# A change to a kernel

A Trainium2 kernel in Tile. Each change is traced through the code before it is run; then its result is given, and at the end why.

## The inputs

From the reference program:

~~~python
D_MODEL = 1024
BATCH = 1
SEQ = 1024
DEPTH = 1
HEAD_DIM = 64
A_Q_HEADS = 6
A_KV_HEADS = 2
A_WINDOW = 128
A_BLOCK = 128
S5_GROUP = 16
S5_CHANNELS = 256
S5_GROUPS = S5_CHANNELS // S5_GROUP
S5_STATE = 64
S5_MIN_NEG = -1e-4
C_Q_HEADS = 6
C_KV_HEADS = 2
N_BRANCH = 3
CMP_BLOCK = 32
CMP_STRIDE = 16
CMP_HIDDEN = 256
SEL_BLOCK = 64
SEL_TOPK = 16
SEL_QCHUNK = 64
C_WINDOW = 512
C_BLOCK = 128
FORCE_BONUS = 1e4
A_WIDTH = A_Q_HEADS * HEAD_DIM
A_KV_WIDTH = A_KV_HEADS * HEAD_DIM
C_WIDTH = C_Q_HEADS * HEAD_DIM
C_KV_WIDTH = C_KV_HEADS * HEAD_DIM
MIX_WIDTH = A_WIDTH + S5_CHANNELS + C_WIDTH
IN_SPLITS = (A_WIDTH, A_KV_WIDTH, A_KV_WIDTH, S5_CHANNELS, C_WIDTH,
             N_BRANCH * C_KV_WIDTH, N_BRANCH * C_KV_WIDTH, C_Q_HEADS * N_BRANCH)
IN_WIDTH = sum(IN_SPLITS)
D_FF = 4 * D_MODEL
NEG_INF = -1e30
kernel_name = "hymba_swa_s5_nsa_hybrid"
~~~

The reference program's inputs, by name, type and shape:

~~~text
x: float32 [1, 1024, 1024]
c: float32 [1, 1024]
norm1_g: float32 [1, 1024]
norm2_g: float32 [1, 1024]
w_ada: float32 [1, 1024, 6144]
b_ada: float32 [1, 6144]
w_in: float32 [1, 1024, 2066]
a_q_gain: float32 [1, 64]
a_k_gain: float32 [1, 64]
a_sinks: float32 [1, 6]
s5_a_re: float32 [1, 16, 64]
s5_a_im: float32 [1, 16, 64]
s5_log_step: float32 [1, 16]
s5_b_re: float32 [1, 16, 64, 16]
s5_b_im: float32 [1, 16, 64, 16]
s5_c_re: float32 [1, 16, 16, 64]
s5_c_im: float32 [1, 16, 16, 64]
s5_d: float32 [1, 256]
s5_w_glu: float32 [1, 256, 256]
s5_b_glu: float32 [1, 256]
c_q_gain: float32 [1, 64]
c_k_gain: float32 [1, 3, 64]
cmp_pe: float32 [1, 2, 32, 64]
cmp_w1: float32 [1, 2, 2048, 256]
cmp_b1: float32 [1, 2, 256]
cmp_w2: float32 [1, 2, 256, 64]
cmp_b2: float32 [1, 2, 64]
out_norm_g: float32 [1, 1024]
w_out: float32 [1, 1024, 1024]
w_ff1: float32 [1, 1024, 4096]
w_ff2: float32 [1, 4096, 1024]
~~~

## The kernel

This version passes the check below. Parts that the changes do not touch are left out, as marked.

~~~python
import math
from contextlib import ExitStack
import concourse.bass as bass
import concourse.tile as tile
from concourse import mybir
from concourse._compat import with_exitstack
F32 = mybir.dt.float32
F32R = mybir.dt.float32r
I32 = mybir.dt.int32
AF = mybir.ActivationFunctionType
ALU = mybir.AluOpType
AX = mybir.AxisListType
PSUM = bass.MemoryType.PSUM
S = 1024
D = 1024
DFF = 4096
NT = 8
KD = 8
NF = DFF // 128
NEG = -1e30
EPS = 1e-6
GELU_C = math.sqrt(2.0 / math.pi)
RND = 12582912.0
MAGIC = 0x5F3759DF - (3 << 23) - (1 << 31)
WGROUPS = (("su", 256), ("aq", 384), ("akv", 256), ("cq", 402), ("cmp", 256), ("ck", 256), ("cv", 256))
SLOTS = dict(k=(1088, 4), b=(1040, 41), r=(804, 2), s=(384, 6))
SMALL = 1240
def r32(ap):
    return ap.bitcast(F32R)
@with_exitstack
def trunk(ctx: ExitStack, tc: tile.TileContext, I, out, tap=lambda name, ap: None, upto=99):
    nc = tc.nc
    pinned = [()]
    class Queue:
        def __init__(self, name, engine):
            self.name, self.engine = name, engine
        def __getattr__(self, op):
            f = getattr(self.engine, op)
            def call(*a, **k):
                ins = f(*a, **k)
                if self.name in pinned[0]:
                    tc.keep_in_program_order(ins)
                return ins
            return call
    V, G, A, PE = (Queue(n, e) for n, e in (("V", nc.vector), ("G", nc.gpsimd), ("A", nc.scalar), ("P", nc.tensor)))
    sb = ctx.enter_context(tc.tile_pool(name="sb", bufs=1))
    pp = ctx.enter_context(tc.tile_pool(name="pp", bufs=1, space=PSUM))
    dr = ctx.enter_context(tc.tile_pool(name="dr", bufs=1, space=bass.MemoryType.DRAM))
    made = [0]
    def page(n, tag="b"):
        assert n <= SLOTS[tag][0]
        made[0] += 1
        return sb.tile([128, n], F32, name=f"{tag}{made[0]}", tag=tag, bufs=SLOTS[tag][1])
    pairs = [pp.tile([128, 1024], F32, name=f"pp{i}") for i in range(2)]
    sg = [pp.tile([128, 512], F32, name=f"ps{i}") for i in range(4)]
    sAB = [p[:, 0:512] for p in pairs]
    small = sb.tile([128, SMALL], F32, name="small")
    small_at = [0]
    def cols(n):
        a = small_at[0]
        small_at[0] += n
        assert small_at[0] <= SMALL
        return small[:, a:a + n]
    def split_lo(eng, lo, src, hi):
        eng.tensor_tensor(out=r32(lo), in0=src, in1=hi, op=ALU.subtract)
    def copy_hi(hi, src, scale=1.0):
        A.activation(out=r32(hi), in_=src, func=AF.Copy, scale=scale)
    def ts(o, a, s, op, s2=None, op2=None, eng=V):
        if op2 is None:
            eng.tensor_scalar(out=o, in0=a, scalar1=s, scalar2=None, op0=op)
        else:
            eng.tensor_scalar(out=o, in0=a, scalar1=s, scalar2=s2, op0=op, op1=op2)
    def tt(o, a, b, op, eng=V):
        eng.tensor_tensor(out=o, in0=a, in1=b, op=op)
    def stt(o, a, s, b, op, op2, eng=V):
        eng.scalar_tensor_tensor(out=o, in0=a, scalar=s, in1=b, op0=op, op1=op2)
    def mm3(o, lh, ll, rh, rl, start, stop):
        PE.matmul(out=o, lhsT=r32(lh), rhs=r32(rh), start=start, stop=False)
        PE.matmul(out=o, lhsT=r32(lh), rhs=r32(rl), start=False, stop=False)
        PE.matmul(out=o, lhsT=r32(ll), rhs=r32(rh), start=False, stop=stop)
    def gelu2(dst, x, w):
        A.activation(out=w, in_=x, func=AF.Square)
        ts(w, w, 0.044715, ALU.mult, 1.0, ALU.add)
        tt(w, w, x, ALU.mult)
        A.activation(out=w, in_=w, func=AF.Tanh, scale=GELU_C)
        if dst is not None:
            stt(dst, w, 1.0, x, ALU.add, ALU.mult)
    c8, c8u, vec = page(128, "s")[0:8], page(128, "s")[0:8], page(128, "s")[0:110]
    X = [page(1024) for _ in range(NT)]
    slab_of = {}
    def load_slab(j):
        slab_of[j] = [page(1024), page(1024)]
        for v in range(2):
            nc.sync.dma_start(out=slab_of[j][v], in_=I["ada1"][j, v])
    def load_x(i):
        nc.sync.dma_start(out=X[i], in_=I["x"][0, i * 128:i * 128 + 128, :])
# ... lines 97 to 103 left out
    wide = sb.tile([128, 240], F32, name="wide")
    G.memset(wide, 0.0)
    G.affine_select(out=wide, in_=wide, pattern=[[-1, 240]], compare_op=ALU.not_equal, fill=1.0,
                    base=0, channel_multiplier=1)
    ident = wide[:, 0:128]
    ones = sb.tile([128, 128], F32, name="ones")
# ... lines 110 to 112 left out
    def rstd_pool(dst, ss, n, width):
        ts(dst, ss, 1.0 / width, ALU.mult, EPS, ALU.add, eng=G)
        tt(dst, dst, mhalf.to_broadcast([128, n]), ALU.pow, eng=G)
    def rstd_newton(y, ss, t, width):
        ts(ss, ss, 1.0 / width, ALU.mult, EPS, ALU.add)
        ts(y.bitcast(I32), ss.bitcast(I32), 1, ALU.logical_shift_right)
        ts(y.bitcast(I32), y.bitcast(I32), -1, ALU.mult, MAGIC, ALU.add)
        for f in (64.0, 16.0, 4.0):
            tt(t, y, y, ALU.mult)
            stt(t, t, f, ss, ALU.mult, ALU.mult)
            stt(y, t, -3.0, y, ALU.add, ALU.mult)
    A.activation(out=c8u, in_=c8, func=AF.Tanh, scale=0.5)
# ... lines 125 to 127 left out
    A.activation(out=cT, in_=sg[2][:, 0:8], func=AF.Copy, scale=0.5)
    PE.transpose(sg[2][:, 128:238], vec, ident[0:110, 0:110])
    VT = cols(110)
    V.tensor_copy(out=VT, in_=sg[2][:, 128:238])
# ... lines 132 to 134 left out
    gqA, gqC = cols(1), cols(1)
# ... lines 136 to 139 left out
    at = 0
# ... lines 141 to 161 left out
        A.activation(out=page(1024, "k"), in_=X[i], func=AF.Square, accum_out=ss1[:, i:i + 1])
# ... lines 163 to 166 left out
    s1, sh1 = cols(8), cols(8)
    for j in range(KD):
# ... lines 169 to 172 left out
        wh, wl = wpair[j % 2]
        s0, w = slab_of[j]
        a = page(128, "s")
        ts(a, s0[:, 0:128], cT[:, 0:1], ALU.mult, 1.0, ALU.mult)
        for k in range(1, KD):
            stt(a, s0[:, k * 128:k * 128 + 128], cT[:, k:k + 1], a, ALU.mult, ALU.add)
        w3 = w.rearrange("p (k c) -> p k c", k=KD)
        tt(w3, w3, cT.rearrange("p (k o) -> p k o", o=1).to_broadcast([128, KD, 128]), ALU.mult, G)
        for m in (512, 256, 128):
            tt(w[:, 0:m], w[:, 0:m], w[:, m:2 * m], ALU.add, G)
        for v, a_, dst in ((0, a, s1), (1, w[:, 0:128], sh1)):
            pc = sg[2][:, 256 + 16 * v + j:257 + 16 * v + j]
            PE.matmul(out=pc, lhsT=a_, rhs=ones[:, 0:1], start=True, stop=True)
            if v == 0:
                ts(dst[:, j:j + 1], pc, bsc1[:, j:j + 1], ALU.add, n1g[:, j:j + 1], ALU.mult)
            else:
                ts(dst[:, j:j + 1], pc, VT[:, 16 + j:17 + j], ALU.add)
        hf = page(1024, "k")
        for half in range(2):
            b = sg[half]
            for i in range(4):
                PE.transpose(b[:, i * 128:i * 128 + 128], X[half * 4 + i][:, j * 128:j * 128 + 128], ident)
            A.activation(out=hf[:, half * 512:half * 512 + 512], in_=b, func=AF.Identity,
                         scale=s1[:, j:j + 1], bias=sh1[:, j:j + 1])
        V.tensor_copy(out=r32(hTh[j]), in_=hf)
        split_lo(V, hTl[j], hf, hTh[j])
        for t in range(NT):
            o = pairs[t // 4][:, (t % 4) * 256:(t % 4) * 256 + 256]
            mm3(o, hTh[j][:, t::8], hTl[j][:, t::8], wh, wl, j == 0 and t % 2 == 0, j == KD - 1 and t % 2 == 1)
    tap("s1", s1)
    tap("sh1", sh1)
    s5c, wgb = page(896), page(1024)
    dB, bgB = s5c[:, 0:256], s5c[:, 256:512]
    wgh, wgl = wgb[:, 0:512], wgb[:, 512:1024]
    CTr, CTn = s5c[:, 512:640], s5c[:, 640:768]
    Pf = s5c[:, 768:896].rearrange("q (i ri gp) -> q i ri gp", i=8, ri=2)
    prow = page(128, "s")[0:24]
    nc.sync.dma_start(out=prow, in_=I["s5r"])
    BB = page(512)
# ... lines 212 to 219 left out
    split_lo(G, wgl, wgr, wgh)
    PE.transpose(sg[3][:, 0:24], prow, ident[0:24, 0:24])
    PE.transpose(sg[3][:, 128:256], crow[:, 0:128], ident)
    PE.transpose(sg[3][:, 256:384], crow[:, 128:256], ident)
    prm = cols(24)
    V.tensor_copy(out=prm, in_=sg[3][:, 0:24])
    V.tensor_copy(out=CTr, in_=sg[3][:, 128:256])
    ts(CTn, sg[3][:, 256:384], -1.0, ALU.mult)
    def exp_full(o, a, k, r, bits):
        ts(r, a, -88.0, ALU.max, 88.7, ALU.min)
        ts(k, r, 1.4426950408889634, ALU.mult, RND, ALU.add)
        ts(k, k, RND, ALU.subtract)
# ... lines 232 to 234 left out
        V.tensor_copy(out=bits.bitcast(I32), in_=k)
# ... lines 236 to 255 left out
    A.activation(out=sn, in_=ph, func=AF.Sin)
    A.activation(out=cs, in_=ph, func=AF.Sin, scale=0.5)
# ... lines 258 to 261 left out
    def cmul(eng, o, a, b, w1, w2):
        m = a.shape[1]
        v1 = w1[:, 0:m * 16].rearrange("q (m ri gp) -> q m ri gp", m=m, ri=2)
        v2 = w2[:, 0:m * 16].rearrange("q (m ri gp) -> q m ri gp", m=m, ri=2)
        bc = lambda x: x.rearrange("q (m ri gp) -> q m ri gp", m=1, ri=1).to_broadcast([128, m, 2, 8])
        tt(v1, a, bc(b[:, 0, :]), ALU.mult, eng)
        tt(v2, a, bc(b[:, 1, :]), ALU.mult, eng)
        tt(o[:, :, 0, :], v1[:, :, 0, :], v2[:, :, 1, :], ALU.subtract, eng)
        tt(o[:, :, 1, :], v1[:, :, 1, :], v2[:, :, 0, :], ALU.add, eng)
# ... lines 271 to 278 left out
        G.tensor_copy(out=Pf[:, i], in_=Pr[:, 7 - i])
# ... lines 280 to 284 left out
    V.reciprocal(out=den, in_=den)
# ... lines 286 to 301 left out
    AB = [page(1024), page(1024)]
    ABv = [x.rearrange("q (gp c) -> q gp c", gp=8) for x in AB]
    w4 = lambda b: b.rearrange("q (gp r p) -> q gp r p", gp=8, r=8)
    def outer(eng, o, w, pa, xa, pb, xb, op):
        pw = lambda x: x.rearrange("q r (gp o) -> q gp r o", o=1).to_broadcast([128, 8, 8, 16])
        xw = lambda x: x.rearrange("q gp (o p) -> q gp o p", o=1).to_broadcast([128, 8, 8, 16])
        tt(w4(o), pw(pa), xw(xa), ALU.mult, eng)
        tt(w4(w), pw(pb), xw(xb), ALU.mult, eng)
        tt(o, o, w, op, eng)
# ... lines 311 to 313 left out
    aq_d = dr.tile([S, 384], F32, name="aq_d")
    cq_d = dr.tile([S, 384], F32, name="cq_d")
    mixB_d = dr.tile([128, 4096], F32, name="mixB_d")
    rqA, rqC = cols(48), cols(48)
    tq1, tq2 = cols(48), cols(48)
    rkA, rkC = cols(16), cols(32)
    gates = cols(144)
# ... lines 321 to 323 left out
    G.affine_select(out=rowok, in_=rowok, pattern=[[0, 1]], compare_op=ALU.is_ge, fill=0.0, base=-31,
                    channel_multiplier=1)
    def heads(x, n):
        return x.rearrange("p (h d) -> p h d", h=n)
    def head_ss(dst, ps, n):
        s = page(384, "s")[:, 0:n * 64]
        A.activation(out=s, in_=ps, func=AF.Square)
        V.tensor_reduce(out=dst, in_=heads(s, n), axis=AX.X, op=ALU.add)
    def load_group(name):
        return [c for kk in range(KD // 2) for c in load_w(name, kk)]
    def project(w, n, evac):
        for t in range(NT):
            o = sg[t % 2][:, 0:n]
            for k in range(KD):
                mm3(o, hTh[k][:, t * 128:t * 128 + 128], hTl[k][:, t * 128:t * 128 + 128],
                    w[k][0], w[k][1], k == 0, k == KD - 1)
            evac(t, o)
    def evac_q(dram, r, gate=False):
        def f(t, o):
            s = page(384, "s")
            A.activation(out=s, in_=o[:, 0:384], func=AF.Copy)
            nc.sync.dma_start(out=dram[t * 128:t * 128 + 128, :], in_=s)
            head_ss(r[:, t * 6:t * 6 + 6], o[:, 0:384], 6)
            if gate:
                A.activation(out=gat[:, t], in_=o[:, 384:402], func=AF.Tanh, scale=0.5)
        return f
    def kstack(src, gain, dst):
        for half in range(2):
            b = sg[2 + half]
            for i in range(4):
                PE.transpose(b[:, i * 128:i * 128 + 128], src(half * 4 + i), ident)
            for kv in range(2):
                pr = slice(kv * 64, kv * 64 + 64)
                po = slice(64 - kv * 64, 128 - kv * 64)
                d = dst(kv)[:, half * 512:half * 512 + 512]
                A.activation(out=r32(d[pr]), in_=b[pr], func=AF.Identity, scale=gain[pr])
                stt(r32(d[po]), b[pr], gain[pr], d[pr], ALU.mult, ALU.subtract)
    def vstack(dst, src):
        sv = src.rearrange("p (kv d) -> p kv d", kv=2)
        dv = dst.rearrange("p (kv x d) -> p kv x d", kv=2, x=2)
        for kv in range(2):
            A.activation(out=r32(dv[:, kv, kv]), in_=sv[:, kv], func=AF.Copy)
            tt(r32(dv[:, kv, 1 - kv]), sv[:, kv], dv[:, kv, kv], ALU.subtract)
    def knorm(raw, r, n):
        tt(raw, raw, r.rearrange("p (t h o) -> p t h o", t=8, o=1).to_broadcast([128, 8, n, 64]), ALU.mult)
    def newton_in_place(r, n):
        V.tensor_copy(out=tq2[:, 0:n], in_=r)
        rstd_newton(r, tq2[:, 0:n], tq1[:, 0:n], 64)
# ... lines 372 to 374 left out
        for half in range(2):
# ... lines 376 to 386 left out
    def group_aq(w):
        project(w, 384, evac_q(aq_d, rqA))
        newton_in_place(rqA, 48)
    def group_akv(w):
        VA = [page(1024) for _ in range(2)]
        kraw = page(1024)
        krv = kraw.rearrange("p (t c) -> p t c", t=8)
        def evac(t, o):
            A.activation(out=krv[:, t], in_=o[:, 0:128], func=AF.Copy)
            head_ss(rkA[:, t * 2:t * 2 + 2], o[:, 0:128], 2)
            vstack(VA[t // 4][:, t % 4 * 256:t % 4 * 256 + 256], o[:, 128:256])
# ... lines 398 to 400 left out
        KA = [page(1024) for _ in range(2)]
        kstack(lambda t: krv[:, t], VT[:, 73:74], lambda kv: KA[kv])
        return KA, VA
    def group_cq(w):
        project(w, 402, evac_q(cq_d, rqC, True))
        newton_in_place(rqC, 48)
        ts(gates, gates, 0.5, ALU.mult, 0.5, ALU.add)
        g0 = gat.rearrange("p t (h b) -> p t h b", b=3)[:, 0, :, 0]
        ts(g0, g0, rowok, ALU.mult)
    def raw_pair():
        r = [page(1024) for _ in range(2)]
        return r, lambda t: r[t // 4][:, t % 4 * 256:t % 4 * 256 + 256]
    def group_cmp(w):
        both, raw = raw_pair()
        project(w, 256, lambda t, o: A.activation(out=raw(t), in_=o, func=AF.Copy))
        T2 = [page(1040) for _ in range(2)]
        for i in range(2):
            to_t2(lambda t: raw(t)[:, i * 128:i * 128 + 128], T2[i])
        return T2
    def group_ck(w):
        both, raw = raw_pair()
        def evac(t, o):
            A.activation(out=raw(t), in_=o, func=AF.Copy)
            head_ss(rkC[:, t * 4:t * 4 + 4], o, 4)
# ... lines 425 to 433 left out
    def group_cv(w):
        VC = [[page(1024) for _ in range(2)] for _ in range(2)]
        def evac(t, o):
            for br in range(2):
                vstack(VC[br][t // 4][:, t % 4 * 256:t % 4 * 256 + 256], o[:, br * 128:br * 128 + 128])
        project(w, 256, evac)
        return VC
    def s5_main():
# ... lines 442 to 447 left out
        W = [[page(1024) for _ in range(2)] for _ in range(2)]
# ... lines 449 to 451 left out
        Y = [page(1024) for _ in range(2)]
# ... lines 453 to 508 left out
    def s5_readout_table():
        CA = [page(1024), page(1024)]
        wc = page(1024)
        cv3 = lambda x: x.rearrange("q (gp p) -> q gp p", gp=8)
        pf = lambda ri: Pf[:, :, ri, :]
        outer(G, CA[0], wc, pf(0), cv3(CTr), pf(1), cv3(CTn), ALU.add)
        outer(G, CA[1], wc, pf(0), cv3(CTn), pf(1), cv3(CTr), ALU.subtract)
        return CA
    def s5_rotation_table():
        uw = cols(32).rearrange("q (t ri gp) -> q t ri gp", t=2, ri=2)
        ucw1, ucw2 = cols(16), cols(16)
        G.tensor_copy(out=uw[:, 0, 0, :], in_=cs)
        G.tensor_copy(out=uw[:, 0, 1, :], in_=sn)
        T = [page(1024), page(1024)]
# ... lines 523 to 546 left out
        MG = page(1024)
# ... lines 548 to 551 left out
    def s5_carry(Sj, T, MG):
# ... lines 553 to 558 left out
        t1, t2 = page(1024, "k"), page(1024, "k")
# ... lines 560 to 565 left out
        V.tensor_tensor_scan(out=qi, data0=MG, data1=zi, initial=0.0, op0=ALU.mult, op1=ALU.add)
        tt(t1, qi, Ti, ALU.mult, G)
        V.tensor_tensor_scan(out=qr, data0=MG, data1=zr, initial=0.0, op0=ALU.mult, op1=ALU.add)
# ... lines 569 to 576 left out
        H = []
# ... lines 578 to 583 left out
    def s5_readout(Y, CA, H):
        BD = [[page(1024) for _ in range(2)] for _ in range(2)]
# ... lines 586 to 697 left out
        A.activation(out=hT2, in_=b[:, 0:256], func=AF.Copy, scale=0.5)
# ... lines 699 to 727 left out
    mod_d = dr.tile([4, 1024], F32, name="mod_d")
    def ada2(v):
        a = page(1024)
        for k in range(KD):
            sl = page(1024)
            nc.sync.dma_start(out=sl, in_=wada[k * 128:k * 128 + 128, v * D:v * D + D])
            if k == 0:
                ts(a, sl, cT[:, 0:1], ALU.mult, 1.0, ALU.mult, eng=G)
            else:
                ts(sl, sl, cT[:, k:k + 1], ALU.mult, 1.0, ALU.mult, eng=G)
                tt(a, a, sl, ALU.add, G)
        r = page(1024)[0:1]
        nc.sync.dma_start(out=r, in_=I["rowv"][:, 1158 + (v - 2) * D:1158 + (v - 1) * D])
        for h in range(2):
            c = slice(h * 512, h * 512 + 512)
            PE.matmul(out=sg[3][0:1], lhsT=ones[:, 0:1], rhs=a[:, c], start=True, stop=True)
            tt(r[:, c], sg[3][0:1], r[:, c], ALU.add)
        if v == 4:
            g = page(1024)[0:1]
            nc.sync.dma_start(out=g, in_=I["rowv"][:, 5254:6278])
            stt(r, r, 1.0, g, ALU.add, ALU.mult)
        nc.sync.dma_start(out=mod_d[v - 2:v - 1, :], in_=r)
    def mod_row(dst, v):
        nc.sync.dma_start(out=dst, in_=mod_d[v - 2:v - 1, :].to_broadcast([128, 1024]))
    T, MG = s5_rotation_table()
# ... lines 753 to 756 left out
    H = s5_carry(Sj, T, MG)
    CA = s5_readout_table()
    KA, VA = group_akv(w)
# ... lines 760 to 767 left out
    KC = [page(1088, "k") for _ in range(4)]
    Ksel, Kwin = KC[0:2], KC[2:4]
    cmc, Vcb = page(896), page(256)
    b1B = cmc[:, 0:512].rearrange("p (i n) -> p i n", i=2)
# ... lines 772 to 774 left out
    nc.sync.dma_start(out=cmc[:, 640:896], in_=I["cw2"])
    Vcmp = [Vcb[:, i * 128:i * 128 + 128] for i in range(2)]
    ssk, rsk = cols(1), cols(1)
    compress(0, T2[0])
    ada2(3)
    group_ck(w)
    w = load_group("cv")
    compress(1, T2[1])
    ada2(4)
    VC = group_cv(w)
    ada2(5)
    for kv in range(2):
        tap(f"KA{kv}", KA[kv])
        tap(f"Ksel{kv}", Ksel[kv])
        tap(f"Kwin{kv}", Kwin[kv])
        tap(f"Vcmp{kv}", Vcmp[kv][0:64])
    tap("gates", gates)
    tap("rqA", rqA)
    tap("rqC", rqC)
    if upto <= 3:
        return
    mS, mWA, mCb = page(1024), page(896), page(512)
    mW, mA = mWA[:, 0:640], mWA[:, 640:896]
    for m in (mS, mWA, mCb):
        G.memset(m, 0.0)
    def causal(ap):
        G.affine_select(out=ap, in_=ap, pattern=[[-1, 128]], compare_op=ALU.is_ge, fill=NEG, base=0,
                        channel_multiplier=1)
    def far(ap):
        G.affine_select(out=ap, in_=ap, pattern=[[1, 128]], compare_op=ALU.is_gt, fill=NEG, base=0,
                        channel_multiplier=-1)
    far(mA[:, 0:128])
# ... lines 807 to 810 left out
    G.affine_select(out=mCb.rearrange("p (n c) -> p n c", n=8), in_=mCb.rearrange("p (n c) -> p n c", n=8),
                    pattern=[[128, 8], [-16, 64]], compare_op=ALU.is_ge, fill=NEG, base=-31, channel_multiplier=1)
    nsink = cols(6)
    nc.sync.dma_start(out=nsink, in_=I["rowv"][:, 1152:1158].to_broadcast([128, 6]))
    ts(nsink, nsink, -1.0, ALU.mult)
    WO = {}
    def load_wo(f, ga1B):
        raw = page(1024)
        nc.sync.dma_start(out=raw, in_=I["wo"][f])
        stt(raw, raw, VT[:, 64 + f:65 + f], ga1B, ALU.mult, ALU.mult)
        h, l = page(1024), page(1024)
        copy_hi(h, raw)
        split_lo(V, l, raw, h)
        WO[f] = (h, l)
    s_i, t_i, s_n = [0], [0], [0]
    sm8 = cols(160)
    def spair():
        s_i[0] += 1
        return pairs[s_i[0] % 2]
    def tbank():
        t_i[0] += 1
        return sg[t_i[0] % 3]
    def smalls():
        s_n[0] += 1
        a = (s_n[0] % 8) * 20
        return sm8[:, a:a + 20]
    def merge(*lanes):
        todo = []
        for i, (steps, a, b) in enumerate(lanes):
            for j, s in enumerate(steps):
                todo.append((a + (b - a) * (j + 0.5) / len(steps), i, j, s))
        for _, _, _, s in sorted(todo, key=lambda x: x[:3]):
            s()
    def q_steps(u, n, kv, dram, r, gcol):
        def load():
            raw = page(384, "s")
            nc.sync.dma_start(out=raw, in_=dram[n * 128:n * 128 + 128, :])
            q_raw[gcol is gqA, n] = raw
        def scale():
            qd = page(384, "s")
            c0 = n * 6 + kv * 3
            four = lambda x: x.to_broadcast([128, 3, 2, 64])
            tt(qd.rearrange("p (h o d) -> p h o d", h=3, o=2),
               four(q_raw[gcol is gqA, n][:, kv * 192:kv * 192 + 192].rearrange("p (h o d) -> p h o d", h=3, o=1)),
               four(r[:, c0:c0 + 3].rearrange("p (h o d) -> p h o d", o=1, d=1)), ALU.mult, G)
            u.append(qd)
        def turn():
            qd = u.pop()
            b = tbank()
            for g in range(3):
                PE.transpose(b[:, g * 128:g * 128 + 128], qd[:, g * 128:g * 128 + 128], ident)
            q = page(768)
            A.activation(out=r32(q[:, 0:384]), in_=b[:, 0:384], func=AF.Identity, scale=gcol)
            stt(r32(q[:, 384:768]), b[:, 0:384], gcol, q[:, 0:384], ALU.mult, ALU.subtract)
            u.append(q)
        return ([load] if kv == 0 else []) + [scale], [turn]
    def scores(S_, off, u, g, K, k0, w):
        done = 0
        while done < w:
            a = off + done
            m = min(w - done, 512 - a % 512)
            for p_ in range(2):
                PE.matmul(out=S_[:, a:a + m], lhsT=r32(u[:, p_ * 384 + g * 128:p_ * 384 + g * 128 + 128]),
                          rhs=r32(K[:, k0 + done:k0 + done + m]), start=(p_ == 0), stop=(p_ == 1))
            done += m
    def mask_max(S_, m, acc):
        V.tensor_tensor_reduce(out=S_, in0=S_, in1=m, scale=-1.0, scalar=1e30, op0=ALU.add, op1=ALU.min, accum_out=acc)
    def pv_steps(parts, o, first, last):
        got = []
        def turn(i):
            pf_, vs, nk = parts[i]
            b = tbank()
            for g in range(3):
                PE.transpose(b[0:nk, g * 128:g * 128 + 128], pf_(g), ident)
            u = page(768)
            copy_hi(u[0:nk, 0:384], b[0:nk, 0:384])
            split_lo(V, u[0:nk, 384:768], b[0:nk, 0:384], u[0:nk, 0:384])
            got.append(u)
        def mult(i):
            _, vs, nk = parts[i]
            for p_ in range(2):
                PE.matmul(out=o, lhsT=r32(vs[0:nk, :]), rhs=r32(got[i][0:nk, p_ * 384:p_ * 384 + 384]),
                          start=(first and i == 0 and p_ == 0), stop=(last and i == len(parts) - 1 and p_ == 1))
        def step(i):
            if i < len(parts):
                turn(i)
            if i >= LAG:
                mult(i - LAG)
        return [lambda i=i: step(i) for i in range(len(parts) + LAG)]
    def combine(dst, o, kv):
        mine, other = slice(kv * 64, kv * 64 + 64), slice(64 - kv * 64, 128 - kv * 64)
        t = page(384, "s")
        A.activation(out=t[mine], in_=o[other], func=AF.Copy)
        tt(dst[mine], o[mine], t[mine], ALU.add)
    def finish_steps(st, o):
        def parts():
            u = page(768)
            copy_hi(u[:, 0:384], o)
            split_lo(V, u[:, 384:768], o, u[:, 0:384])
            t = page(384, "s")
            A.activation(out=t, in_=o, func=AF.Square)
            st.append((u, t))
        def norm():
            u, t = st.pop()
            z = tbank()[:, 0:1]
            for g in range(3):
                PE.matmul(out=z, lhsT=t[:, g * 128:g * 128 + 128], rhs=ones[:, 0:1], start=(g == 0), stop=(g == 2))
            sm = smalls()
            V.tensor_copy(out=sm[:, 0:1], in_=z)
            rstd_pool(sm[:, 1:2], sm[:, 0:1], 1, 384)
            st.append(lambda i: (u[:, i * 128:i * 128 + 128], u[:, 384 + i * 128:512 + i * 128]))
            st.append(sm[:, 1:2])
        return [parts, norm]
    def proj_steps(n, fs, st):
        def half(dh):
            o = tbank()
            c = slice(dh * 512, dh * 512 + 512)
            for i, f in enumerate(fs):
                h, l = st[0](i)
                mm3(o, h, l, WO[f][0][:, c], WO[f][1][:, c], i == 0, i == len(fs) - 1)
            if st[1] is None:
                tt(x2[n][:, c], o, x2[n][:, c], ALU.add)
            else:
                stt(x2[n][:, c], o, st[1], x2[n][:, c], ALU.mult, ALU.add)
        return [lambda: half(0), lambda: half(1)]
    def a_soft(n, kv, u, parts):
        S_ = spair()
        sm = smalls()
        nm, l, es = sm[:, 0:3], sm[:, 3:6], sm[:, 6:9]
        c0, w, k0 = (0, 256, (n - 1) * 128) if n else (128, 128, 0)
        P = []
        for kb in ([n - 1, n] if n else [0]):
            c = 128 * (kb - n + 1)
            parts.append((lambda g, c=c: P[0][:, g * 256 + c:g * 256 + c + 128],
                          VA[kb // 4][:, kb % 4 * 256 + kv * 128:kb % 4 * 256 + kv * 128 + 128], 128))
        def mult():
            for g in range(3):
                scores(S_, g * 256 + c0, u[0], g, KA[kv], k0, w)
        def top():
            for g in range(3):
                a = g * 256 + c0
                mask_max(S_[:, a:a + w], mA[:, c0:256], nm[:, g:g + 1])
            ns = nsink[:, kv * 3:kv * 3 + 3]
            tt(nm, nm, ns, ALU.min)
            tt(es, nm, ns, ALU.subtract)
        def expo():
            P.append(page(768))
            for g in range(3):
                a = g * 256 + c0
                A.activation(out=P[0][:, a:a + w], in_=S_[:, a:a + w], func=AF.Exp, scale=-1.0, bias=nm[:, g:g + 1],
                             accum_out=l[:, g:g + 1])
            A.activation(out=es, in_=es, func=AF.Exp)
            tt(l, l, es, ALU.add)
            V.reciprocal(out=l, in_=l)
            for g in range(3):
                a = g * 256 + c0
                ts(P[0][:, a:a + w], P[0][:, a:a + w], l[:, g:g + 1], ALU.mult, 1.0, ALU.mult, eng=G)
        return [mult, top, expo]
    def c_soft(n, kv, br, u, parts):
        tail = n == NT - 1
        K = (Ksel if br == 1 else Kwin)[kv]
        k0 = 0 if br == 1 else max(0, n - 4) * 128
        w = 128 * (n + 1) if br == 1 else 128 * min(n + 1, 5)
        has_c = (br == 2) == tail
        W_ = w + (64 if has_c else 0)
        off = 0 if W_ <= 512 else 512 - W_ // 2
        key0 = (0 if has_c else 64) if br == 1 else k0
        at = 64 if (has_c and br == 1) else 0
        segs = [(br, at, w, mS[:, 1024 - w:1024] if br == 1 else mW[:, 640 - w:640])]
        if has_c:
            segs.append((0, 0 if br == 1 else w, 64, mCb[:, n * 64:n * 64 + 64]))
        sm = smalls()
        nm, l = sm[:, 0:9], sm[:, 9:18]
        gv = gat[:, n, kv * 9:kv * 9 + 9]
        Pts, Ss = [], []
        for b_, a, m, _ in segs:
            for kk in range(0, m, 128):
                if b_ == 0:
                    vs = Vcmp[kv]
                else:
                    kb = (k0 + kk) // 128
                    vs = VC[br - 1][kb // 4][:, kb % 4 * 256 + kv * 128:kb % 4 * 256 + kv * 128 + 128]
                nk = min(128, m - kk)
                parts.append((lambda g, a=a + kk, nk=nk: Pts[g][:, a:a + nk], vs, nk))
        def mult(g):
            Ss.append(spair())
            scores(Ss[g], off, u[0], g, K, key0, W_)
            for b_, a, m, mk in segs:
                i = g * 3 + b_
                mask_max(Ss[g][:, off + a:off + a + m], mk, nm[:, i:i + 1])
        def expo(g):
            Pt = page(W_)
            Pts.append(Pt)
            for b_, a, m, mk in segs:
                i = g * 3 + b_
                A.activation(out=Pt[:, a:a + m], in_=Ss[g][:, off + a:off + a + m], func=AF.Exp, scale=-1.0,
                             bias=nm[:, i:i + 1], accum_out=l[:, i:i + 1])
        def norm(g):
            i0, i1 = g * 3 + min(x[0] for x in segs), g * 3 + max(x[0] for x in segs) + 1
            if len(segs) == 2 and br == 2:
                i1, st = g * 3 + 3, 2
            else:
                st = 1
            lv = l[:, i0:i1:st]
            V.reciprocal(out=lv, in_=lv)
            tt(lv, lv, gv[:, i0:i1:st], ALU.mult)
            for b_, a, m, _ in segs:
                i = g * 3 + b_
                ts(Pts[g][:, a:a + m], Pts[g][:, a:a + m], l[:, i:i + 1], ALU.mult, 1.0, ALU.mult, eng=G)
        return [lambda: mult(0), lambda: (mult(1), expo(0)), lambda: (norm(0), mult(2), expo(1)),
                lambda: (norm(1), expo(2)), lambda: norm(2)]
    LAG = 2
    PIN = "PVA"
    q_raw, o_of = {}, {}
    ga1B = page(1024)
    mod_row(ga1B, 2)
    x2 = [page(1024) for _ in range(NT)]
    for t in range(NT):
        nc.sync.dma_start(out=x2[t], in_=I["x"][0, t * 128:t * 128 + 128, :])
    for f in range(5):
        load_wo(f, ga1B)
    h2h = [None, None]
    h2l = [None, None]
    ss2, rs2 = cols(8), cols(8)
    sB = {}
    def norm2_steps(t):
        hf = t // 4
        hold = []
        def scale():
            if h2h[hf] is None:
                if not sB:
                    sB[3], sB[4] = page(1024), page(1024)
                    mod_row(sB[3], 3)
                    mod_row(sB[4], 4)
                h2h[hf] = [page(1024) for _ in range(4)]
                h2l[hf] = [page(1024) for _ in range(4)]
            h = page(1024)
            A.activation(out=h, in_=x2[t], func=AF.Square, accum_out=ss2[:, t:t + 1])
            rstd_pool(rs2[:, t:t + 1], ss2[:, t:t + 1], 1, D)
            stt(h, x2[t], rs2[:, t:t + 1], sB[4], ALU.mult, ALU.mult)
            tt(h, h, sB[3], ALU.add)
            hold.append(h)
        def turn(q4):
            b = tbank()
            for e in range(2):
                k = q4 * 2 + e
                PE.transpose(b[:, e * 128:e * 128 + 128], hold[0][:, k * 128:k * 128 + 128], ident)
            c = t % 4 * 128
            hh, hl = (x[hf][q4].rearrange("d (e t) -> d e t", e=2)[:, :, c:c + 128] for x in (h2h, h2l))
            bv = b[:, 0:256].rearrange("d (e t) -> d e t", e=2)
            copy_hi(hh, bv)
            split_lo(V, hl, bv, hh)
        return [scale], [lambda q4=q4: turn(q4) for q4 in range(4)]
    units = [("a", n, kv, 0) for n in range(NT) for kv in range(2)]
    units += [("c", n, kv, br) for n in reversed(range(NT)) for kv in range(2) for br in (1, 2)]
    Q = {}
    def q_of(i):
        if i >= len(units):
            return [], []
        m, n, kv, br = units[i]
        if (m, n, kv) in Q:
            return [], []
        Q[m, n, kv] = []
        return q_steps(Q[m, n, kv], n, kv, *((aq_d, rqA, gqA) if m == "a" else (cq_d, rqC, gqC)))
    def soft_of(i, parts):
        if i >= len(units):
            return []
        m, n, kv, br = units[i]
        if m == "a":
            return a_soft(n, kv, Q[m, n, kv], parts)
        return c_soft(n, kv, br, Q[m, n, kv], parts)
    def after_steps(m, n):
        st = []
        steps = finish_steps(st, o_of[m, n])
        if m == "c":
            return steps + proj_steps(n, [5, 6, 7], st)
        mb = []
        def load():
            t = page(512)
            nc.gpsimd.dma_start(out=r32(t).rearrange("p (x t) -> p x t", x=4),
                                in_=mixB_d.rearrange("p (x t) -> p x t", x=4)[:, :, n * 128:n * 128 + 128])
            mb.append(lambda i: (t[:, i * 128:i * 128 + 128], t[:, 256 + i * 128:384 + i * 128]))
            mb.append(None)
        return [load, steps[0]] + proj_steps(n, [3, 4], mb) + [steps[1]] + proj_steps(n, [0, 1, 2], st)
    for i in range(2):
        for s in sum(q_of(i), []):
            s()
    pinned[0] = PIN
    parts = []
    for s in soft_of(0, parts):
        s()
    late = []
    norm2_at = {(3, 1, 2): 7, (2, 0, 2): 6, (2, 1, 2): 5, (1, 0, 2): 4}
    n2 = []
    for i, (m, n, kv, br) in enumerate(units):
        if kv == 0 and br < 2:
            o_of[m, n] = page(384, "s")
        o = sg[3][:, 0:384]
        nxt = []
        pre_q, turn_q = q_of(i + 2)
        soft = soft_of(i + 1, nxt)
        values = pv_steps(parts, o, br < 2, br != 1)
        if br != 1:
            values.append(lambda: combine(o_of[m, n], o, kv))
        merge((pre_q, 0, 0.2), (soft, 0, 0.85), (values, 0, 1), (late, 0.1, 1), (turn_q, 0.5, 0.9), (n2, 0.1, 0.9))
        late = after_steps(m, n) if kv == 1 and br != 1 else []
        n2 = []
        if (n, kv, br) in norm2_at and m == "c":
            n2 = sum(norm2_steps(norm2_at[n, kv, br]), [])
        parts = nxt
        if (m, n, kv) == ("a", NT - 1, 0):
            for f in range(5, 8):
                load_wo(f, ga1B)
    ga2B = None
    def load_ff(i):
        raw = page(1024, "k")
        nc.sync.dma_start(out=raw, in_=I["ff1"][i])
        a = (page(1024), page(1024))
        copy_hi(a[0], raw)
        split_lo(G, a[1], raw, a[0])
        raw = page(1024, "k")
        nc.sync.dma_start(out=raw, in_=I["w_ff2"][0, i * 128:i * 128 + 128, :])
        tt(raw, raw, ga2B, ALU.mult, G)
        b = (page(1024), page(1024))
        copy_hi(b[0], raw)
        split_lo(G, b[1], raw, b[0])
        return a, b
    def ff1(a, f, half):
        o = sAB[half]
        for k in range(KD):
            c = slice(k % 2 * 512, k % 2 * 512 + 512)
            w = slice(k * 128, k * 128 + 128)
            mm3(o, a[0][:, w], a[1][:, w], h2h[half][k // 2][:, c], h2l[half][k // 2][:, c], k == 0, k == KD - 1)
        r = page(512, "k")
        A.activation(out=r, in_=o, func=AF.Relu)
        A.activation(out=r, in_=r, func=AF.Square)
        c = slice(half * 512, half * 512 + 512)
        V.tensor_copy(out=r32(f[0][:, c]), in_=r)
        split_lo(V, f[1][:, c], r, f[0][:, c])
    def ff2(f, b, last):
        for t in range(NT):
            for dh in range(2):
                o = sg[(t * 2 + dh) % 4]
                s, c = slice(t * 128, t * 128 + 128), slice(dh * 512, dh * 512 + 512)
                mm3(o, f[0][:, s], f[1][:, s], b[0][:, c], b[1][:, c], True, True)
                tt(x2[t][:, c], o, x2[t][:, c], ALU.add)
            if last:
                nc.sync.dma_start(out=out[t * 128:t * 128 + 128, :], in_=x2[t])
    pinned[0] = ()
    ga2B = page(1024)
    mod_row(ga2B, 5)
    nxt = load_ff(0)
    for s in late:
        s()
    for t in (3, 2, 1, 0):
        for s in sum(norm2_steps(t), []):
            s()
    prev = None
    for i in range(NF):
        (a, b), nxt = nxt, None
        f = (page(1024), page(1024))
        ff1(a, f, 1)
        if i + 1 < NF:
            nxt = load_ff(i + 1)
        ff1(a, f, 0)
        if prev is not None:
            ff2(*prev, False)
        prev = (f, b)
    ff2(*prev, True)
def pack(inputs):
    import numpy as np
    I = {k: np.asarray(v) for k, v in inputs.items()}
    f = lambda a: np.ascontiguousarray(a)
# ... lines 1184 to 1201 left out
    span = lambda *ab: np.concatenate([np.arange(a, b) for a, b in ab])
    cols = [span((640, 896)), span((0, 384)), span((384, 640)), span((896, 1280), (2048, 2066)),
            span((1280, 1408), (1664, 1792)), span((1408, 1664)), span((1792, 2048))]
    group = lambda a: a.reshape(4, 2, 128, -1).transpose(0, 2, 1, 3).reshape(-1)
    return dict(
        x=f(I["x"]), c8=f(I["c"].reshape(8, 128)), vec=f(vec), s5r=f(s5r),
        s5b=f(s5b.transpose(1, 3, 0, 2, 4).reshape(128, 256)),
        s5c=f(s5c.transpose(2, 3, 0, 1, 4).reshape(128, 256)),
        wglu=f(I["s5_w_glu"][0].reshape(2, 128, 256).transpose(1, 0, 2).reshape(128, 512)),
        rowv=f(np.concatenate([I["s5_d"][0], I["s5_b_glu"][0], I["cmp_b1"][0].reshape(-1), I["cmp_b2"][0].reshape(-1),
                               I["a_sinks"][0], I["b_ada"][0][2048:], I["norm2_g"][0]])[None]),
        cw1=f(I["cmp_w1"][0].reshape(2, 4, 4, 128, 256).transpose(0, 1, 3, 2, 4).reshape(2, 4, 128, 1024)),
        cw2=f(I["cmp_w2"][0].reshape(2, 2, 128, 64).transpose(2, 0, 1, 3).reshape(128, 256)),
        ada1=f(np.stack([wa[:, :, 1], wa[:, :, 0]]).transpose(3, 0, 2, 1, 4).reshape(8, 2, 128, 1024)),
        w_ada=f(I["w_ada"]),
        w_in=f(np.concatenate([group(wi[:, c]) for c in cols])),
        wo=f(np.concatenate([wog(wo[0:384]), wo[384:640].reshape(2, 128, 1024), wog(wo[640:1024])])),
        ff1=f(I["w_ff1"][0].reshape(8, 128, 32, 128).transpose(2, 1, 0, 3).reshape(32, 128, 1024)),
        w_ff2=f(I["w_ff2"]),
    )
def kernel(**inputs):
    import concourse.bacc as _bacc
    from concourse.bass_utils import run_bass_kernel_spmd as _run
    nc = _bacc.Bacc("TRN2", target_bir_lowering=False, num_devices=1)
    arrays = {f"in_{k}_dram": a for k, a in pack(inputs).items()}
    I = {k[3:-5]: nc.dram_tensor(k, a.shape, mybir.dt.from_np(a.dtype), kind="ExternalInput").ap()
         for k, a in arrays.items()}
    out = nc.dram_tensor("out_0_dram", (S, D), F32, kind="ExternalOutput").ap()
    with tile.TileContext(nc) as tc:
        trunk(tc, I, out)
    r = _run(nc, [arrays], core_ids=[0])
    return r.results[0]["out_0_dram"].reshape(1, S, D)
~~~

## The check

Each version is built for the chip and then run in the instruction-level simulator with its race detector on. The run must end, and the outputs must be finite and agree with the reference within bounds. A version can fail by a data race, a semaphore race, a deadlock, NaN or inf, wrong values, a read of memory that it has not written, or a refusal by the build. The simulator fills memory that was never written with NaN and refuses most reads of bytes that still belong to an earlier tile. Tile gives a tile its slot at its first write; tiles of one tag take their slots in the order in which the code first writes them, while other ready work may be reordered; a deadlock over slots is found when the kernel is built.

## Change 1, to the kernel above

~~~diff
--- before.py
+++ after.py
@@ -834,13 +834,14 @@
         s_n[0] += 1
         a = (s_n[0] % 8) * 20
         return sm8[:, a:a + 20]
-    def merge(*lanes):
-        todo = []
-        for i, (steps, a, b) in enumerate(lanes):
-            for j, s in enumerate(steps):
-                todo.append((a + (b - a) * (j + 0.5) / len(steps), i, j, s))
-        for _, _, _, s in sorted(todo, key=lambda x: x[:3]):
-            s()
+    plan = []
+    def at(steps, t0, t1):
+        for j, f in enumerate(steps):
+            plan.append((t0 + (t1 - t0) * (j + 0.5) / len(steps), len(plan), f))
+    def run_plan():
+        for _, _, f in sorted(plan, key=lambda x: x[:2]):
+            f()
+        plan.clear()
     def q_steps(u, n, kv, dram, r, gcol):
         def load():
             raw = page(384, "s")
@@ -902,8 +903,9 @@
         t = page(384, "s")
         A.activation(out=t[mine], in_=o[other], func=AF.Copy)
         tt(dst[mine], o[mine], t[mine], ALU.add)
-    def finish_steps(st, o):
+    def finish_steps(st, o_):
         def parts():
+            o = o_()
             u = page(768)
             copy_hi(u[:, 0:384], o)
             split_lo(V, u[:, 384:768], o, u[:, 0:384])
@@ -922,9 +924,9 @@
             st.append(sm[:, 1:2])
         return [parts, norm]
     def proj_steps(n, fs, st):
-        def half(dh):
-            o = tbank()
-            c = slice(dh * 512, dh * 512 + 512)
+        def quarter(dq):
+            o = tbank()[:, 0:256]
+            c = slice(dq * 256, dq * 256 + 256)
             for i, f in enumerate(fs):
                 h, l = st[0](i)
                 mm3(o, h, l, WO[f][0][:, c], WO[f][1][:, c], i == 0, i == len(fs) - 1)
@@ -932,7 +934,7 @@
                 tt(x2[n][:, c], o, x2[n][:, c], ALU.add)
             else:
                 stt(x2[n][:, c], o, st[1], x2[n][:, c], ALU.mult, ALU.add)
-        return [lambda: half(0), lambda: half(1)]
+        return [lambda dq=dq: quarter(dq) for dq in range(4)]
     def a_soft(n, kv, u, parts):
         S_ = spair()
         sm = smalls()
@@ -1019,7 +1021,8 @@
                 ts(Pts[g][:, a:a + m], Pts[g][:, a:a + m], l[:, i:i + 1], ALU.mult, 1.0, ALU.mult, eng=G)
         return [lambda: mult(0), lambda: (mult(1), expo(0)), lambda: (norm(0), mult(2), expo(1)),
                 lambda: (norm(1), expo(2)), lambda: norm(2)]
-    LAG = 2
+    LAG = 1
+    A_DUR, A_LEAD, A_GAP, C_PART, C_FIX, C_LEAD, C_GAP = 5.5, 6.0, 2.0, 1.0, 0.5, 1.0, 2.0
     PIN = "PVA"
     q_raw, o_of = {}, {}
     ga1B = page(1024)
@@ -1063,27 +1066,11 @@
         return [scale], [lambda q4=q4: turn(q4) for q4 in range(4)]
     units = [("a", n, kv, 0) for n in range(NT) for kv in range(2)]
     units += [("c", n, kv, br) for n in reversed(range(NT)) for kv in range(2) for br in (1, 2)]
-    Q = {}
-    def q_of(i):
-        if i >= len(units):
-            return [], []
-        m, n, kv, br = units[i]
-        if (m, n, kv) in Q:
-            return [], []
-        Q[m, n, kv] = []
-        return q_steps(Q[m, n, kv], n, kv, *((aq_d, rqA, gqA) if m == "a" else (cq_d, rqC, gqC)))
-    def soft_of(i, parts):
-        if i >= len(units):
-            return []
-        m, n, kv, br = units[i]
-        if m == "a":
-            return a_soft(n, kv, Q[m, n, kv], parts)
-        return c_soft(n, kv, br, Q[m, n, kv], parts)
     def after_steps(m, n):
         st = []
-        steps = finish_steps(st, o_of[m, n])
+        finish = finish_steps(st, lambda: o_of[m, n])
         if m == "c":
-            return steps + proj_steps(n, [5, 6, 7], st)
+            return finish, proj_steps(n, [5, 6, 7], st)
         mb = []
         def load():
             t = page(512)
@@ -1091,36 +1078,47 @@
                                 in_=mixB_d.rearrange("p (x t) -> p x t", x=4)[:, :, n * 128:n * 128 + 128])
             mb.append(lambda i: (t[:, i * 128:i * 128 + 128], t[:, 256 + i * 128:384 + i * 128]))
             mb.append(None)
-        return [load, steps[0]] + proj_steps(n, [3, 4], mb) + [steps[1]] + proj_steps(n, [0, 1, 2], st)
-    for i in range(2):
-        for s in sum(q_of(i), []):
-            s()
-    pinned[0] = PIN
-    parts = []
-    for s in soft_of(0, parts):
-        s()
-    late = []
+        return [load] + finish, proj_steps(n, [3, 4], mb) + proj_steps(n, [0, 1, 2], st)
     norm2_at = {(3, 1, 2): 7, (2, 0, 2): 6, (2, 1, 2): 5, (1, 0, 2): 4}
-    n2 = []
-    for i, (m, n, kv, br) in enumerate(units):
+    T, Q, soft_end = 0.0, {}, -99.0
+    for m, n, kv, br in units:
+        parts = []
+        if (m, n, kv) not in Q:
+            Q[m, n, kv] = u = []
+            pre, turn = q_steps(u, n, kv, *((aq_d, rqA, gqA) if m == "a" else (cq_d, rqC, gqC)))
+        else:
+            pre = turn = []
+        if m == "a":
+            soft = a_soft(n, kv, Q[m, n, kv], parts)
+            dur, lead, gap = A_DUR, A_LEAD, A_GAP
+        else:
+            soft = c_soft(n, kv, br, Q[m, n, kv], parts)
+            dur = len(parts) * C_PART + C_FIX
+            lead, gap = dur * C_LEAD, C_GAP
+        s0 = max(soft_end, T - lead - gap)
+        soft_end = T - gap
+        at(pre, s0 - 8, s0 - 5)
+        at(turn, s0 - 3, s0 - 2)
+        at(soft, s0, soft_end)
         if kv == 0 and br < 2:
-            o_of[m, n] = page(384, "s")
+            at([lambda m=m, n=n: o_of.update({(m, n): page(384, "s")})], T, T)
         o = sg[3][:, 0:384]
-        nxt = []
-        pre_q, turn_q = q_of(i + 2)
-        soft = soft_of(i + 1, nxt)
         values = pv_steps(parts, o, br < 2, br != 1)
         if br != 1:
-            values.append(lambda: combine(o_of[m, n], o, kv))
-        merge((pre_q, 0, 0.2), (soft, 0, 0.85), (values, 0, 1), (late, 0.1, 1), (turn_q, 0.5, 0.9), (n2, 0.1, 0.9))
-        late = after_steps(m, n) if kv == 1 and br != 1 else []
-        n2 = []
-        if (n, kv, br) in norm2_at and m == "c":
-            n2 = sum(norm2_steps(norm2_at[n, kv, br]), [])
-        parts = nxt
+            values.append(lambda m=m, n=n, kv=kv: combine(o_of[m, n], o, kv))
+        at(values, T, T + dur)
+        T += dur
+        if kv == 1 and br != 1:
+            fin, proj = after_steps(m, n)
+            at(fin, T, T + 3)
+            at(proj, T + 3, T + 3 + (9 if m == "a" else 5))
+            T += 0 if m == "a" else 3
+        if m == "c" and (n, kv, br) in norm2_at:
+            at(sum(norm2_steps(norm2_at[n, kv, br]), []), T + 2, T + 8)
         if (m, n, kv) == ("a", NT - 1, 0):
-            for f in range(5, 8):
-                load_wo(f, ga1B)
+            at([lambda f=f: load_wo(f, ga1B) for f in range(5, 8)], T, T + 3)
+    pinned[0] = PIN
+    run_plan()
     ga2B = None
     def load_ff(i):
         raw = page(1024, "k")
@@ -1160,8 +1158,6 @@
     ga2B = page(1024)
     mod_row(ga2B, 5)
     nxt = load_ff(0)
-    for s in late:
-        s()
     for t in (3, 2, 1, 0):
         for s in sum(norm2_steps(t), []):
             s()
~~~

### Trace

1. The hunks, in order.
- `merge` becomes `plan`, `at`, `run_plan`: steps are stored with a time and emitted later, sorted.
- `finish_steps` takes `o_`, a lazy getter for `o_of` (tag `s`).
- `proj_steps` cuts two 512-column halves into four 256-column quarters, each in a `tbank` bank (`sg[0..2]`).
- `LAG` goes from 2 to 1, and timing constants appear.
- `q_of`, `soft_of` and the warm-up go; `after_steps` returns `finish` and the projections separately.
- The unit loop now plans all units, then sets `pinned[0] = PIN` and calls `run_plan()`. It moves pages of tags `b` (41 slots) and `s` (6), `sm8`, `pairs` and `sg`.
- The trailing `late` loop goes, its steps now being in the plan.

2. Names and closures. `at` was earlier an integer (`at = 0`); every group load precedes the redefinition, and `c_soft` has its own local `at`. `T` rebinds the rotation table after `s5_carry` used it. Loop lambdas bind `m=m, n=n, kv=kv`. `o_of` is filled at `T`, before the first `combine` of that group, whose time is later than `T`. `Q[m, n, kv]` is passed as a list and read only when steps run. These close.

3. Quarters: 256 fp32 columns fit one 2 KiB bank, and each quarter's group starts with `i == 0`. The Trainium skill says a `first_mm` clears the bits over the whole bank; each quarter has a bank from `tbank()` and finishes its group before another writer takes that bank in emission order. This closes.

4. `spair()`: `a_soft` calls it while planning, so units 0 to 15 alternate over the two pairs, and `c_soft` calls it inside `mult` when run. Rotation order agrees with soft order. Nothing wrong here.

5. `smalls()`: is its rotation still safe? Both soft functions call it at planning: unit i takes slot (i+1) % 8, 48 calls in all. `norm` calls it at run time, so group k takes (49+k) % 8. Take k = 4 (a, n = 4): 53 % 8 = 5. Unit 12 has 13 % 8 = 5 too. Units last 5.5, so group 4 ends at T = 55; `norm` is the third of three steps in 55..58, at 57.5, writing `sm[:, 1:2]`. Unit 12 has T = 66, s0 = max(58.5, 58) = 58.5, end 64; its `top` comes at 61.25 and writes `nm = sm[:, 0:3]`, the same columns. The quarters reading `st[1]` are steps 4 to 7 of eight over 58..67, from 63.06 on. They multiply by unit 12's `nm[1]`, a negated maximum, instead of the reciprocal norm. Tile orders the accesses in emission order, so this is no race but wrong finite values in rows 512 to 639, if the kernel builds.

6. Slots of tag `b`, at the passage from a to c units. T after the 16 a units is 88. Pages that live through 88..95: `x2` 8; `WO` 16 (f 0 to 4 wait for the last a projection, 5 to 7 are for c); `VC` 4; `mS`, `mWA`, `mCb` 3; `Vcb` 1. That is 32, leaving 9. `KA`, `VA` and `ga1B` have ended.

7. The times there. Unit 16 (c, 7, 0, 1): 8 parts, dur 8.5, T = 88; value steps at 88.47, 89.42, 90.36, 91.31, 92.25, 93.19, 94.14 and on. Its three `Pt` pages live until turn(7), at 95.08, as each turn reads all three g. Unit 17: 6 parts, dur 6.5, T = 96.5, s0 = max(86, 88) = 88, end 94.5; steps at 88.65, 89.95, 91.25, 92.55, 93.85, with `expo` in the second, third and fourth. Unit 18: T = 103, s0 = max(94.5, 92.5) = 94.5, `turn` at 92.0. Group a, n = 7: mixB `load` 88.5, `parts` 89.5, `norm` 90.5; quarters at 91.56, 92.69, 93.81, 94.94 for f 3 and 4, and the rest to 99.4.

8. The running count, in emission order:
- 88.47: 32 + 3 `Pt` of unit 16 + its q + u0 = 37.
- 88.5: mixB page, 38. 89.42: u1 in, u0 out, 38.
- 89.5: `parts` u, 39. 89.95: first `Pt` of 17, 40. 90.36: u2 for u1, 40.
- 91.25: `mult(2)` ends q, second `Pt` enters, 40. 91.31: u3 for u2, 40.
- 92.0: q of unit 18, 41.
- 92.25: u4 must take the slot of u3. `turn(4)` precedes `mult(3)` on PE, and `mult(3)` needs only u3, so the slot comes: 41.
- 92.55: the third `Pt` of 17 wants a 42nd slot.

9. Can that still be met? `expo(2)` stalls on ACT. PE goes on: quarter 92.69, the transposes of turn(5) at 93.19, then `mult(4)`, which needs only u4. u4 is released and the third `Pt` takes it. Live again: 32 + 6 `Pt` + mixB + `parts` u + q of 18 = 41.

10. Next u5, written by `copy_hi(u[0:nk, 0:384], b[0:nk, 0:384])` on ACT, needs a slot. PE emits quarter 93.81, the transposes of turn(6), then `mult(5)`, whose `rhs` is u5. Everything that would free a page lies behind it, among it the mixB page and `WO[3]`, `WO[4]` after the quarter at 94.94; the `Pt` of 16 after turn(7) and those of 17 after that unit's own turns; q of 18 after the `mult(2)` of unit 19; `parts` u and `WO[0]` to `WO[2]` after 99.4. `pinned[0] = PIN` with "PVA" calls `keep_in_program_order` for PE, V and A, so PE cannot pass `mult(5)`, and V waits at `split_lo` of u5. GpSimd's scalings free no page by themselves.

11. Was this closed before? In the earlier schedule `late` put both mixB halves at 0.42 and 0.55 of unit 16, before `expo(2)` at about 0.6, which freed the mixB page and four `WO` pages first. Nine time units of quarters, after `fin`, move that release past u5, so the old slack is gone.

12. Remaining: tag `s` holds a raw q, a `qd`, `o_of` and temporaries, apparently within six. The left-out lines own no `b` page seen to live past their groups; `gat` is set there and presumably views `gates`, which is in `small`.

13. Weighing: the slot cycle (steps 8 to 10) is met while the kernel is built, before any value exists. The `sm8` clash of step 5 would give wrong values if the page total were smaller than counted by one or two. The forecast is a deadlock over the slots of tag `b`, with wrong values as second choice.

Verdict before the run: it deadlocks (chance of passing: 3 in 100).

### Result

The version deadlocked.

~~~text
DeadlockException: Deadlock detected!
Tile k852_7935 (needed by I-7936, InstDMACopy from kernel.py::1125) is waiting for a slot of tag 'k' of pool 'sb' (bufs=4); all of that tag's slots are held by k246_2576, k247_2577, k248_2578, k249_2579.
Tile b530_5092 (needed by I-5093, InstActivation from kernel.py::40) is waiting for a slot of tag 'b' of pool 'sb' (bufs=41); all of that tag's slots are held by b251_2581, b329_3198, b330_3199, b331_3200, b332_3201, b343_3497, b344_3498, b345_3499, b347_3525, b348_3526, b349_3527, b350_3528, b351_3529, b352_3530, b353_3531, b354_3532, b356_3544, b357_3545, b359_3551, b360_3552, b362_3558, b363_3559, b365_3565, b366_3566, b368_3572, b369_3573, b501_4866, b503_4878, b504_4879, b506_4896, b508_4908, b509_4909, b510_4915, b513_4928, b514_4929, b519_4989, b521_5005, b523_5016, b525_5043, b527_5064 [cut]
If the tiles on a line above must be live at the same time, raise bufs= for their tag or give some of them another tag.
  line 1226, in kernel: with tile.TileContext(nc) as tc:
~~~

## Trying a fix

Steps 8 to 10 found it: b530 is u5's `copy_hi`, wanting a 42nd of 41 `b` slots; b519 is mixB, b365 to b369 `WO[3]`, `WO[4]`. The list is cut. The last a projections should finish before unit 16's value steps; small-n groups need slack too. Step 5's `sm8` clash needs separate columns.

~~~diff
--- before.py
+++ after.py
@@ -919,8 +919,8 @@
                 PE.matmul(out=z, lhsT=t[:, g * 128:g * 128 + 128], rhs=ones[:, 0:1], start=(g == 0), stop=(g == 2))
             sm = smalls()
-            V.tensor_copy(out=sm[:, 0:1], in_=z)
-            rstd_pool(sm[:, 1:2], sm[:, 0:1], 1, 384)
+            V.tensor_copy(out=sm[:, 18:19], in_=z)
+            rstd_pool(sm[:, 19:20], sm[:, 18:19], 1, 384)
             st.append(lambda i: (u[:, i * 128:i * 128 + 128], u[:, 384 + i * 128:512 + i * 128]))
-            st.append(sm[:, 1:2])
+            st.append(sm[:, 19:20])
         return [parts, norm]
     def proj_steps(n, fs, st):
@@ -1113,5 +1113,5 @@
             at(fin, T, T + 3)
             at(proj, T + 3, T + 3 + (9 if m == "a" else 5))
-            T += 0 if m == "a" else 3
+            T += (12 if n == NT - 1 else 0) if m == "a" else (3 if n > 2 else 8)
         if m == "c" and (n, kv, br) in norm2_at:
             at(sum(norm2_steps(norm2_at[n, kv, br]), []), T + 2, T + 8)
~~~

Unit 16's values start at 100, after the last a quarter at 99.44, so the handover peaks near 38 `b` slots. The wider gap after n = 2 and n = 1 releases each finish page before the next values, leaving a recount of at most 41 beside the norm2 pages. Columns 18 and 19 belong to no soft unit. Risk lies in the exact fit at 41 and in left-out lines, but the count favours a pass. Chance of passing: 84 in 100.

The patched version passed the check.

The build now ends and the outputs agree, though the patched version was not run on a chip. The patch cures the slot cycle, but gives up the overlap of the last a quarters with unit 16's value steps, and that of the c quarters of n = 2 and n = 1 with the value steps after them. The gap of 8 also follows n = 0, where no unit follows. That gap, the amount 12 and the new `sm8` columns were not tested alone; the recount of at most 41 leaves no spare slot.

## Why change 1 failed

A slot of tag `b` comes back only when its page's last reader has run, and `tc.keep_in_program_order(ins)` keeps PE, V and A in emission order. So the release must not depend on the instruction that waits for the slot: it must not come after that instruction on the same pinned engine, nor wait for it through another engine. A release emitted later on another engine can still serve, as `mult(3)` and `mult(4)` do in steps 8 and 9; for u5 every release on PE lies behind `mult(5)`, which reads u5. The rule comes from the stated check and the printed `Queue`. Before the change the `late` lane, emitted within the next unit, supplied that release in time.

On a chip. The build stops while the instructions are being ordered, so no program exists and nothing reaches a chip.

The trace in hindsight. Steps 8 to 10 decided it, and they hold: 32 long-lived pages plus nine others fill 41 slots, and the page that cannot be had is u5.

Step 12 rested on left-out lines and a guess ("apparently within six", "presumably views `gates`"). The failing message names no `s` tile, and the patched version passes with six `s` slots.

The second fault, in step 5, recounts correctly: 53 % 8 and 13 % 8 are both 5, and unit 12's `top` at 61.25 lies between `norm` at 57.5 and the readers from 63.06. No run showed it, since the deadlock came first. The patched version does not have it: `norm` uses columns 18 and 19, which the soft units leave alone.

To carry over. When work that frees pool slots is moved later in a kernel whose engines are pinned to program order, count the live pages of each tag along the new emission order, and check that, for each page wanted when all slots are full, some release can run without the instruction that writes that page.
